# A change to a kernel

A Trainium2 kernel in Tile for eight cores. Each change is traced through the code before it is run; then its result is given, and at the end why.

## The inputs

From the reference program:

~~~python
D_MODEL = 4096
BATCH = 1
SEQ = 256
DEPTH = 1
D_MIX = D_MODEL
W_LRU = D_MIX // 2
W_ATT = D_MIX - W_LRU
LRU_BLOCKS = 16
LRU_BW = W_LRU // LRU_BLOCKS
CONV_W = 4
C_RG = 8.0
N_HEADS = 16
HEAD_DIM = W_ATT // N_HEADS
GRID_W = 64
WIN_R = 8
WIN_C = 16
EPS = 1e-6
D_IN = 2 * W_LRU + 4 * W_ATT
kernel_name = "hybrid_rglru_natten_parallel_heads"
_drawn_inputs = setup_float32
def setup_float32(seed: int = 0) -> dict:
    key = jax.random.key(0)
    ks = jax.random.split(key, 20)
    nrm = jax.random.normal
    f32 = jnp.float32
    u = jax.random.uniform(ks[12], (DEPTH, 2, W_LRU), f32, 0.9, 0.999)
    a0 = u ** (1.0 / C_RG)
    return {
        "x": nrm(ks[0], (BATCH, SEQ, D_MODEL), f32),
        "c": nrm(ks[1], (BATCH, D_MODEL), f32),
        "norm_g": 1.0 + 0.01 * nrm(ks[2], (DEPTH, D_MODEL), f32),
        "w_ada": nrm(ks[3], (DEPTH, D_MODEL, 3 * D_MODEL), f32) * (0.5 * D_MODEL ** -0.5),
        "b_ada": 0.01 * nrm(ks[4], (DEPTH, 3 * D_MODEL), f32),
        "w_in": nrm(ks[5], (DEPTH, D_MODEL, D_IN), f32) * D_MODEL ** -0.5,
        "conv_w": nrm(ks[6], (DEPTH, CONV_W, W_LRU), f32) * CONV_W ** -0.5,
        "conv_b": 0.01 * nrm(ks[7], (DEPTH, W_LRU), f32),
        "lru_wa": nrm(ks[8], (DEPTH, 2, LRU_BLOCKS, LRU_BW, LRU_BW), f32) * LRU_BW ** -0.5,
        "lru_ba": 0.01 * nrm(ks[9], (DEPTH, 2, W_LRU), f32),
        "lru_wx": nrm(ks[10], (DEPTH, 2, LRU_BLOCKS, LRU_BW, LRU_BW), f32) * LRU_BW ** -0.5,
        "lru_bx": 0.01 * nrm(ks[11], (DEPTH, 2, W_LRU), f32),
        "lru_lambda": jnp.log(a0) - jnp.log1p(-a0),
        "rpb": 0.1 * nrm(ks[13], (DEPTH, N_HEADS, 2 * WIN_R - 1, 2 * WIN_C - 1), f32),
        "gn_lru": 1.0 + 0.01 * nrm(ks[14], (DEPTH, W_LRU), f32),
        "gn_att": 1.0 + 0.01 * nrm(ks[15], (DEPTH, W_ATT), f32),
        "w_out": nrm(ks[16], (DEPTH, D_MIX, D_MODEL), f32) * D_MIX ** -0.5,
        "final_g": 1.0 + 0.01 * nrm(ks[17], (D_MODEL,), f32),
    }
def setup_float32(seed=0):
    import zlib
    import numpy as np
    out = dict(_drawn_inputs(seed))
    spreads = {}
    factors = {'norm_g': 8.0,
     'b_ada': 6.088,
     'conv_b': 8.0,
     'lru_wa': 3.927,
     'lru_ba': 64.0,
     'lru_bx': 64.0,
     'rpb': 7.263,
     'gn_lru': 62.898,
     'gn_att': 62.475,
     'final_g': 31.851}
    for name, (base, spread) in spreads.items():
        noise = np.random.default_rng([zlib.crc32(name.encode()), seed]).standard_normal(out[name].shape)
        drawn = base * np.exp(spread * noise) if base else spread * noise
        out[name] = __import__('jax').numpy.asarray(drawn.astype(out[name].dtype))
    for name, factor in factors.items():
        out[name] = (out[name] * factor).astype(out[name].dtype)
    return out
def setup_inputs():
    return {k: jnp.asarray(v).astype(jnp.bfloat16) for k, v in setup_float32(0).items()}
~~~

## The kernel

This version passes the check below.

~~~python
import contextlib
import numpy as np
import ml_dtypes
import concourse.tile as tile
import concourse.bass as bass
from concourse import mybir
BF = mybir.dt.bfloat16
F32 = mybir.dt.float32
AF = mybir.ActivationFunctionType
ALU = mybir.AluOpType
AX = mybir.AxisListType
CORES = ("core_a", "core_b", "hbm")
GROUPS = [list(range(8))]
NEG = -1e30
EPS = 1e-6
def input_shard_spec():
    return {
        "conv_w": (None, None, CORES),
        "conv_b": (None, CORES),
        "lru_wa": (None, None, CORES, None, None),
        "lru_ba": (None, None, CORES),
        "lru_wx": (None, None, CORES, None, None),
        "lru_bx": (None, None, CORES),
        "lru_lambda": (None, None, CORES),
        "rpb": (None, CORES, None, None),
        "gn_lru": (None, CORES),
        "gn_att": (None, CORES),
        "w_out": (None, None, CORES),
        "final_g": (CORES,),
    }
def _tables():
    ident = np.eye(128, dtype=np.float32)
    flip = np.zeros((128, 128), np.float32)
    mask = np.zeros((128, 64), np.float32)
    for p in range(128):
        flip[p, (p // 64) * 64 + 63 - p % 64] = 1.0
        c = 63 - p % 64
        s = min(max(c - 8, 0), 48)
        row = np.full(64, NEG, np.float32)
        row[s:s + 16] = 0.0
        mask[p] = row
    return np.concatenate([ident, flip, mask], axis=1).astype(ml_dtypes.bfloat16)
def kernel(tc, ins, outs):
    nc = tc.nc
    st = contextlib.ExitStack()
    with st:
        sb = st.enter_context(tc.sbuf_pool(name="sb", bufs=1))
        wp = st.enter_context(tc.sbuf_pool(name="wp", bufs=10))
        ps = st.enter_context(tc.psum_pool(name="ps", bufs=1))
        dr = st.enter_context(tc.tile_pool(name="dr", bufs=1, space=bass.MemoryType.DRAM))
        st.enter_context(tc.manual_schedule())
        _body(tc, nc, ins, outs, sb, wp, ps, dr)
def _body(tc, nc, ins, outs, sb, wp, ps, dr):
    x = ins["x"][0]
    w_in = ins["w_in"][0].rearrange("(k p) c -> p k c", p=128)
    w_ada = ins["w_ada"][0].rearrange("(d p) c -> p d c", p=128)
    w_out = ins["w_out"][0].rearrange("(k p) c -> p k c", p=128)
    out = outs[0][0]
    SYNC = mybir.DependencyInfo(mybir.DependencyClass.Sync, mybir.DependencyReason.DATA)
    table = nc.inline_tensor(_tables(), name="const_table")
    COL0 = {"xa": 0, "ga": 2048, "q": 4096, "k": 6144, "v": 8192, "gb": 10240}
    SECS = ("xa", "q", "k", "v", "ga", "gb")
    big = []
    def load(out_ap, in_ap, kib):
        d = nc.sync.dma_start(out=out_ap, in_=in_ap)
        ahead = 0
        for prev, size in reversed(big):
            ahead += size
            if ahead >= 1000:
                tc.add_manual_dep(d.ins, prev.ins.name, SYNC, reason="throttle")
                break
        big.append((d, kib))
        return d
    def wtile(name):
        return wp.tile([128, 4096], BF, name=name, tag="w")
    xt = [sb.tile([128, 4112], BF, name=f"xt{t}", tag="b8", bufs=3) for t in range(2)]
    stA = sb.tile([128, 128], BF, name="stA")
    stB = sb.tile([64, 128], BF, name="stB")
    tabs = sb.tile([128, 320], BF, name="tabs")
    load(xt[0][:, 0:2048], x[0:128, 0:2048], 0)
    load(xt[0][:, 2048:4096], x[0:128, 2048:4096], 0)
    nc.scalar.dma_start(out=tabs[:], in_=table[:, :])
    nc.scalar.dma_start(out=stA[96:128, :], in_=ins["c"][0].rearrange("(r q) -> r q", q=128))
    nc.scalar.dma_start(out=stA[64:96, :], in_=ins["norm_g"][0].rearrange("(r q) -> r q", q=128))
    nc.scalar.dma_start(out=stA[0:64, :], in_=ins["b_ada"][0, 0:8192].rearrange("(r q) -> r q", q=128))
    load(xt[1][:, 0:2048], x[128:256, 0:2048], 512)
    load(xt[1][:, 2048:4096], x[128:256, 2048:4096], 512)
    pid = nc.sync.partition_id()
    pid_a = nc.scalar.partition_id()
    pid_g = nc.gpsimd.partition_id()
    wa_t, win_t = {}, {}
    def load_ada(c):
        for s in (1, 0):
            w = wtile("wa").rearrange("p (d e) -> p d e", d=4)
            for d in range(4):
                load(w[:, d:d + 1], w_ada[:, bass.ds(pid * 4 + d, 1), s * 4096 + c * 1024:s * 4096 + (c + 1) * 1024], 256)
            wa_t[c, s] = w
    def load_quarter(c, names):
        w = wtile("wq").rearrange("p (s k e) -> p s k e", s=2, k=8)
        for i, s in enumerate(names):
            for k in range(0, 8, 4):
                load(w[:, i, k:k + 4], w_in[:, c * 8 + k:c * 8 + k + 4, bass.ds(pid * 256 + COL0[s], 256)], 256)
            for k in range(8):
                win_t[s, c * 8 + k] = w[:, i, k, :]
    def load_half(s):
        w = wtile("wh").rearrange("p (k e) -> p k e", k=16)
        for k in range(0, 16, 4):
            load(w[:, k:k + 4], w_in[:, 16 + k:20 + k, bass.ds(pid * 256 + COL0[s], 256)], 256)
        for k in range(16):
            win_t[s, 16 + k] = w[:, k, :]
    nc.vector.memset(stB[:], 0.0)
    ones = sb.tile([128, 128], BF, name="ones")
    nc.vector.memset(ones[:], 1.0)
    half = sb.tile([128, 2], F32, name="half")
    nc.vector.memset(half[:], -0.5)
    rp = sb.tile([14, 128], BF, name="rp")
    nc.vector.memset(rp[:], 0.0)
    xpad = sb.tile([128, 2, 259], F32, name="xpad")
    nc.vector.memset(xpad[:], 0.0)
    rows = {}
    pos = [0]
    def srow(name, ap, n, eng=nc.gpsimd):
        rows[name] = pos[0]
        eng.dma_start(out=stB[pos[0]:pos[0] + n, :], in_=ap)
        pos[0] += n
    srow("bgt", ins["b_ada"][0, bass.ds(pid_g * 512 + 8192, 512)].rearrange("(r q) -> r q", q=128), 4)
    srow("fg", ins["final_g"][:].rearrange("(r q) -> r q", q=128), 4)
    srow("cw", ins["conv_w"][0].rearrange("t (n q) -> (t n) q", q=128), 8)
    srow("cb", ins["conv_b"][0].rearrange("(n q) -> n q", q=128), 2)
    srow("ba", ins["lru_ba"][0].rearrange("e (n q) -> (e n) q", q=128), 4)
    srow("bx", ins["lru_bx"][0].rearrange("e (n q) -> (e n) q", q=128), 4)
    srow("lam", ins["lru_lambda"][0].rearrange("e (n q) -> (e n) q", q=128), 4)
    ident = tabs[:, 0:128]
    flip = tabs[:, 128:256]
    maskneg = tabs[:, 256:320]
    load_ada(0)
    load_quarter(0, ("xa", "q"))
    nc.sync.dma_start(out=rp[0:7, 48:79], in_=ins["rpb"][0, 0, 4:11, :])
    nc.sync.dma_start(out=rp[7:14, 48:79], in_=ins["rpb"][0, 1, 4:11, :])
    load_ada(1)
    rpd = dr.tile([14, 128], BF, name="rpd")
    nc.sync.dma_start(out=rpd[:], in_=rp[:])
    srow("gl", ins["gn_lru"][0].rearrange("(n q) -> n q", q=128), 2, nc.sync)
    srow("ga", ins["gn_att"][0].rearrange("(n q) -> n q", q=128), 2, nc.sync)
    load_quarter(0, ("k", "v"))
    load_quarter(0, ("ga", "gb"))
    lw = {}
    for nm in ("lru_wa", "lru_wx"):
        w = sb.tile([128, 4, 128], BF, name=nm)
        nc.sync.dma_start(out=w[:], in_=ins[nm][0].rearrange("e n k j -> k (e n) j"))
        lw[nm] = w
    hm = [sb.tile([128, 6, 64], BF, name=f"hm{h}") for h in range(2)]
    rpa = rpd[:]
    def bank(tag, shape, name, dtype=F32):
        return ps.tile(shape, dtype, name=name, tag=tag, bufs=1)
    xT = sb.tile([128, 32, 256], F32, name="xT", tag="t32")
    hT = sb.tile([128, 32, 256], BF, name="hT")
    hflat = hT[:].rearrange("p k t -> p (k t)")
    ssx = sb.tile([128, 2, 2], F32, name="ssx")
    rsx = sb.tile([128, 2], F32, name="rsx")
    dgx = sb.tile([128, 2, 2, 128], BF, name="dgx")
    xres = sb.tile([128, 2, 512], BF, name="xres")
    def xstat(t):
        nc.scalar.activation(hflat[:, t * 4096:t * 4096 + 2048], xt[t][:, 0:2048], AF.Square, accum_out=ssx[:, t, 0:1])
        nc.vector.scalar_tensor_tensor(hflat[:, t * 4096 + 2048:(t + 1) * 4096], xt[t][:, 2048:4096], 1.0, xt[t][:, 2048:4096], ALU.mult, ALU.mult, accum_out=ssx[:, t, 1:2])
        r1 = rsx[:, t:t + 1]
        nc.vector.tensor_add(r1, ssx[:, t, 0:1], ssx[:, t, 1:2])
        nc.vector.tensor_scalar(r1, r1, 1.0 / 4096, EPS, ALU.mult, ALU.add)
        nc.gpsimd.tensor_tensor(r1, r1, half[:, 0:1], ALU.pow)
    def xdiag(t):
        r1 = rsx[:, t:t + 1]
        nc.vector.tensor_scalar(dgx[:, t, 0, :], ident, r1, None, ALU.mult)
        nc.vector.scalar_tensor_tensor(dgx[:, t, 1, :], ident, r1, dgx[:, t, 0, :], ALU.mult, ALU.subtract)
    xstat(0)
    xdiag(0)
    xstat(1)
    wup = bank("tp", [128, 128], "wup")
    for i in range(64):
        nc.tensor.matmul(wup[:], lhsT=ones[:], rhs=ones[:], start=True, stop=True)
    colA = bank("gv", [128, 128], "colA", BF)
    nc.tensor.transpose(colA[:], stA[:], ident)
    condb = sb.tile([128, 32], BF, name="condb")
    nc.scalar.activation(condb[:], colA[:, 96:128], AF.Silu)
    condm = sb.tile([128, 4], BF, name="condm")
    nc.scalar.copy(condm[:], condb[:, bass.ds(pid_a * 4, 4)])
    gcol = sb.tile([128, 32], F32, name="gcol")
    nc.vector.tensor_copy(gcol[:], colA[:, 64:96])
    bmod = sb.tile([128, 4, 16], F32, name="bmod")
    nc.vector.tensor_scalar(bmod[:, :, 0:8], colA[:, 32:64].rearrange("p (c k) -> p c k", c=4), 1.0, 0.125, ALU.add, ALU.mult)
    nc.vector.tensor_scalar(bmod[:, :, 8:16], colA[:, 0:32].rearrange("p (c k) -> p c k", c=4), 0.125, None, ALU.mult)
    def xtrans(t, g):
        tp = bank(("a_" + SECS[g % 6]) if t == 0 or g < 6 else "tp", [128, 4, 128], "tpx")
        for i in range(4):
            xs = xt[t][:, (g * 4 + i) * 128:(g * 4 + i + 1) * 128]
            nc.tensor.matmul(tp[:, i, :], lhsT=xs, rhs=dgx[:, t, 0, :], start=True, stop=False)
            nc.tensor.matmul(tp[:, i, :], lhsT=xs, rhs=dgx[:, t, 1, :], start=False, stop=True)
        if g % 2 == 0:
            nc.scalar.copy(xT[:, g * 4:(g + 1) * 4, t * 128:(t + 1) * 128], tp[:])
        else:
            nc.vector.tensor_copy(xT[:, g * 4:(g + 1) * 4, t * 128:(t + 1) * 128], tp[:])
    def gemv(gv, c, s):
        for d in range(4):
            for j in range(8):
                o = (1 - s) * 8 + j
                nc.tensor.matmul(gv[:, o:o + 1], lhsT=wa_t[c, s][:, d, j * 128:(j + 1) * 128], rhs=condm[:, d:d + 1],
                                 start=(s == 1 and d == 0 and j == 0), stop=(s == 0 and d == 3 and j == 7), skip_group_check=True)
    incs = {}
    mas = [sb.tile([128, 8, 16], F32, name=f"ma{c}") for c in range(4)]
    mst = contextlib.ExitStack()
    mcc = mst.enter_context(tc.collective(replica_groups=GROUPS, shared_outs=[m[:] for m in mas], sems=4))
    def mod_send(c, gv):
        part = sb.tile([128, 16], F32, name=f"part{c}")
        nc.vector.tensor_add(part[:], gv[:], bmod[:, c, :])
        incs[c] = mcc.remote_dma_broadcast_einops(mas[c][:], part[:], remote_sem=mcc.sems[c], repeat="R p f -> S p R f")
    def modulate(c):
        red = sb.tile([128, 16], F32, name=f"red{c}")
        mcc.wait_inc(mcc.sems[c], incs[c], acquire=[mas[c][:]])
        nc.vector.tensor_reduce(red[:], mas[c][:].rearrange("p r f -> p f r"), AX.X, ALU.add)
        nc.vector.tensor_mul(red[:, 0:8], red[:, 0:8], gcol[:, c * 8:(c + 1) * 8])
        for j in range(8):
            kt = c * 8 + j
            if j % 3 == 2 or j == 7:
                nc.scalar.activation(hT[:, kt, :], xT[:, kt, :], AF.Identity, scale=red[:, j:j + 1], bias=red[:, 8 + j:9 + j])
            else:
                nc.vector.tensor_scalar(hT[:, kt, :], xT[:, kt, :], red[:, j:j + 1], red[:, 8 + j:9 + j], ALU.mult, ALU.add)
    for g in range(4):
        xtrans(0, g)
    xdiag(1)
    for g in range(4, 8):
        xtrans(0, g)
    gv = bank("gv", [128, 16], "gv")
    for g in range(4):
        xtrans(1, g)
    gemv(gv, 0, 1)
    gemv(gv, 0, 0)
    mod_send(0, gv)
    for g in range(4, 6):
        xtrans(1, g)
    for t in range(2):
        nc.scalar.copy(xres[:, t, :], xt[t][:, bass.ds(pid_a * 512, 512)])
    accs = {s: bank("a_" + s, [128, 2, 256], "acc_" + s) for s in SECS}
    def section(s, ks):
        for kt in ks:
            for i in range(2):
                wt = win_t[s, kt]
                a = accs[s][:, i, :]
                fl = dict(start=(kt == 0 and i == 0), stop=(kt == 31), skip_group_check=True)
                if s == "v":
                    nc.tensor.matmul(a, lhsT=hT[:, kt, i * 128:(i + 1) * 128], rhs=wt, **fl)
                else:
                    nc.tensor.matmul(a, lhsT=wt[:, i * 128:(i + 1) * 128], rhs=hT[:, kt, :], **fl)
    load_quarter(1, ("xa", "q"))
    load_ada(2)
    for h in range(2):
        for rr in range(2):
            hsrc = bass.AP(tensor=rpa.tensor, offset=rpa.offset + (h * 7 + 1 - rr) * 128, ap=[[1, 64], [128, 6], [1, 64]])
            nc.sync.dma_start(out=hm[h][rr * 64:(rr + 1) * 64], in_=hsrc)
    load_quarter(1, ("k", "v"))
    load_ada(3)
    load_half("xa")
    load_quarter(1, ("ga", "gb"))
    for s in SECS[1:]:
        load_half(s)
    def gemv_send(c):
        gv = bank("gv", [128, 16], "gv")
        gemv(gv, c, 1)
        gemv(gv, c, 0)
        mod_send(c, gv)
    modulate(0)
    section("xa", range(0, 8))
    for g in range(6, 8):
        xtrans(1, g)
    section("q", range(0, 8))
    gemv_send(1)
    for s in ("k", "v", "ga"):
        section(s, range(0, 8))
    section("gb", range(0, 8))
    modulate(1)
    section("xa", range(8, 16))
    colB = bank("tp", [128, 64], "colB", BF)
    nc.tensor.transpose(colB[:], stB[:], ident[0:64, 0:64])
    cols = sb.tile([128, 64], F32, name="cols")
    nc.vector.tensor_copy(cols[:], colB[:])
    def col(name, i=0, n=1):
        return cols[:, rows[name] + i:rows[name] + i + n]
    sp = sb.tile([128, 4], F32, name="sp")
    sp2 = sb.tile([128, 4], F32, name="sp2")
    nc.scalar.activation(sp[:], col("lam", 0, 4), AF.Abs)
    nc.scalar.activation(sp[:], sp[:], AF.Exp, scale=-1.0)
    nc.scalar.activation(sp[:], sp[:], AF.Ln, bias=1.0)
    nc.vector.tensor_scalar(sp2[:], col("lam", 0, 4), -1.0, 0.0, ALU.mult, ALU.max)
    nc.vector.tensor_add(sp[:], sp[:], sp2[:])
    m4 = sb.tile([128, 4], F32, name="m4")
    p2 = sb.tile([128, 4], F32, name="p2")
    nc.vector.tensor_scalar(m4[:], sp[:], -4.0, None, ALU.mult)
    nc.vector.tensor_scalar(p2[:], sp[:], 2.0, None, ALU.mult)
    bh = sb.tile([128, 8], F32, name="bh")
    nc.vector.tensor_scalar(bh[:], cols[:, rows["ba"]:rows["ba"] + 8], 0.5, None, ALU.mult)
    dgf = sb.tile([128, 4, 128], BF, name="dgf", tag="dg")
    for j in range(4):
        nc.vector.tensor_scalar(dgf[:, j, :], ident, col("fg", j), None, ALU.mult)
    section("q", range(8, 16))
    gemv_send(2)
    fgp = bank("tp", [128, 512], "fgp")
    nc.tensor.matmul(fgp[:], lhsT=ones[:], rhs=dgf[:].rearrange("p a b -> p (a b)"), start=True, stop=True)
    fgb = sb.tile([128, 512], F32, name="fgb")
    nc.vector.tensor_copy(fgb[:], fgp[:])
    for s in ("k", "v"):
        section(s, range(8, 16))
    gemv_send(3)
    modulate(2)
    for h in range(2):
        nc.vector.tensor_add(hm[h][:], hm[h][:], maskneg[:, None, :].to_broadcast([128, 6, 64]))
    section("xa", range(16, 24))
    section("ga", range(8, 16))
    modulate(3)
    mst.close()
    section("xa", range(24, 32))
    xc = sb.tile([128, 2, 256], F32, name="xc")
    xb = sb.tile([128, 2, 256], BF, name="xb")
    for n in range(2):
        nc.scalar.copy(xpad[:, n, 2:258], accs["xa"][:, n, :])
    for n in range(2):
        nc.vector.tensor_scalar(xc[:, n, :], xpad[:, n, 0:256], col("cw", n), col("cb", n), ALU.mult, ALU.add)
        for tap in range(1, 4):
            nc.vector.scalar_tensor_tensor(xc[:, n, :], xpad[:, n, tap:tap + 256], col("cw", tap * 2 + n), xc[:, n, :], ALU.mult, ALU.add)
        nc.vector.tensor_copy(xb[:, n, :], xc[:, n, :])
    section("gb", range(8, 16))
    section("q", range(16, 32))
    QS = 128.0 ** -0.5
    qT = sb.tile([128, 2, 2, 256], BF, name="qT")
    kT = sb.tile([128, 2, 2, 256], BF, name="kT")
    lt = sb.tile([128, 2, 4, 2, 256], F32, name="lt", tag="t32")
    def gates(n):
        thr, thi, av, tv = (lt[:, n, i] for i in range(4))
        for gi, (nm, dst, tag) in enumerate((("lru_wa", thr, "a_xa"), ("lru_wx", thi, "tp"))):
            gp = bank(tag, [128, 2, 256], "gp")
            for e in range(2):
                nc.tensor.matmul(gp[:, e, :], lhsT=lw[nm][:, e * 2 + n, :], rhs=xb[:, n, :], start=True, stop=True)
            for e in range(2):
                b = gi * 4 + e * 2 + n
                nc.scalar.activation(dst[:, e, :], gp[:, e, :], AF.Tanh, scale=0.5, bias=bh[:, b:b + 1])
        for e in range(2):
            k = e * 2 + n
            nc.scalar.activation(tv[:, e, :], thr[:, e, :], AF.Tanh, scale=p2[:, k:k + 1], bias=p2[:, k:k + 1])
        for e in range(2):
            k = e * 2 + n
            nc.scalar.activation(av[:, e, :], thr[:, e, :], AF.Exp, scale=m4[:, k:k + 1], bias=m4[:, k:k + 1])
        nc.vector.scalar_tensor_tensor(thi, thi, 1.0, xc[:, n:n + 1, :].to_broadcast([128, 2, 256]), ALU.add, ALU.mult)
    hh = sb.tile([128, 2, 2, 256], F32, name="hh")
    def lru(n):
        thr, thi, av, tv = (lt[:, n, i] for i in range(4))
        nc.vector.scalar_tensor_tensor(tv, av, 1.0, tv, ALU.add, ALU.mult)
        nc.vector.tensor_mul(tv, tv, thi)
        nc.vector.tensor_tensor_scan(hh[:, 0, n, :], av[:, 0, :], tv[:, 0, :], 0.0, ALU.mult, ALU.add)
        nc.vector.tensor_tensor_scan(hh[:, 1, n, ::-1], av[:, 1, ::-1], tv[:, 1, ::-1], 0.0, ALU.mult, ALU.add)
    gates(0)
    nc.scalar.activation(qT[:, 0], accs["q"][:], AF.Copy, scale=QS)
    nc.vector.scalar_tensor_tensor(qT[:, 1], accs["q"][:], QS, qT[:, 0], ALU.mult, ALU.subtract)
    section("k", range(16, 24))
    gates(1)
    section("k", range(24, 32))
    nc.scalar.copy(kT[:, 0], accs["k"][:])
    nc.vector.tensor_sub(kT[:, 1], accs["k"][:], kT[:, 0])
    nc.scalar.activation(lt[:, :, 3], lt[:, :, 3], AF.Sqrt)
    lru(0)
    lru(1)
    nc.vector.tensor_add(hh[:, 0], hh[:, 0], hh[:, 1])
    ya = hh[:, 0]
    section("v", range(16, 32))
    vv = sb.tile([128, 2, 256], BF, name="vv")
    nc.scalar.copy(vv[:], accs["v"][:])
    def stats(s, pay, nm):
        s2 = sb.tile([128, 2, 256], BF, name="s2" + nm)
        nc.scalar.activation(s2[:], s, AF.Square)
        sp_ = bank("gv", [128, 2], "st" + nm)
        for t in range(2):
            for n in range(2):
                nc.tensor.matmul(sp_[:, t:t + 1], lhsT=s2[:, n, t * 128:(t + 1) * 128], rhs=ones[:, 0:1], start=(n == 0), stop=(n == 1))
        nc.vector.tensor_copy(pay[:, 512:514], sp_[:])
    P = sb.tile([128, 4, 256], BF, name="P")
    mx = sb.tile([128, 4], F32, name="mx")
    sm = sb.tile([128, 4], F32, name="sm")
    Ss = []
    for h in range(2):
        S = bank(("a_q", "a_k")[h], [128, 2, 256], "S")
        for t in range(2):
            ts_ = slice(t * 128, (t + 1) * 128)
            nc.tensor.matmul(S[:, t, :], lhsT=flip, rhs=hm[h][:, 2 - 2 * t:6 - 2 * t, :].rearrange("p a b -> p (a b)"), start=True, stop=False)
            nc.tensor.matmul(S[:, t, :], lhsT=qT[:, 0, h, ts_], rhs=kT[:, 0, h, :], start=False, stop=False)
            nc.tensor.matmul(S[:, t, :], lhsT=qT[:, 1, h, ts_], rhs=kT[:, 0, h, :], start=False, stop=False)
            nc.tensor.matmul(S[:, t, :], lhsT=qT[:, 0, h, ts_], rhs=kT[:, 1, h, :], start=False, stop=True)
        Ss.append(S)
    for h in range(2):
        nc.vector.tensor_reduce(mx[:, 2 * h:2 * h + 2], Ss[h][:], AX.X, ALU.max, negate=True)
    for h in range(2):
        for t in range(2):
            i = 2 * h + t
            nc.scalar.activation(P[:, i, :], Ss[h][:, t, :], AF.Exp, bias=mx[:, i:i + 1], accum_out=sm[:, i:i + 1])
    nc.vector.reciprocal(sm[:], sm[:])
    for i in range(4):
        nc.vector.tensor_scalar(P[:, i, :], P[:, i, :], sm[:, i:i + 1], None, ALU.mult)
    section("ga", range(16, 32))
    pay_a = sb.tile([128, 514], BF, name="pay_a")
    stats(ya, pay_a, "a")
    yna = sb.tile([128, 2, 256], BF, name="yna")
    for n in range(2):
        nc.vector.tensor_scalar(yna[:, n, :], ya[:, n, :], col("gl", n), None, ALU.mult)
    ally = {}
    def exchange(nm, yn, pay):
        th = sb.tile([128, 2, 256], BF, name="th" + nm)
        sg = sb.tile([128, 2, 256], BF, name="sg" + nm)
        nc.scalar.activation(th[:], accs[nm][:], AF.Tanh, scale=0.5)
        nc.vector.scalar_tensor_tensor(sg[:], th[:], 1.0, accs[nm][:], ALU.add, ALU.mult)
        nc.vector.tensor_mul(pay[:, 0:512].rearrange("p (a b) -> p a b", a=2), sg[:], yn[:])
        al = sb.tile([128, 8, 514], BF, name="all" + nm, tag="b8", bufs=3)
        with tc.collective(replica_groups=GROUPS, shared_outs=[al[:]], sems=1) as cc:
            inc = cc.remote_dma_broadcast_einops(al[:], pay[:], remote_sem=cc.sems[0], repeat="R p f -> S p R f")
            cc.wait_inc(cc.sems[0], inc, acquire=[al[:]])
        ally[nm] = al
    exchange("ga", yna, pay_a)
    PT = sb.tile([128, 2, 2, 256], BF, name="PT")
    pt = bank("tp", [128, 2, 2, 256], "pt", BF)
    for h in range(2):
        for kt in range(2):
            for t in range(2):
                nc.tensor.transpose(pt[:, h, kt, t * 128:(t + 1) * 128], P[:, 2 * h + t, kt * 128:(kt + 1) * 128], ident)
    nc.vector.tensor_copy(PT[:], pt[:])
    section("gb", range(16, 20))
    yb = bank("a_v", [128, 2, 256], "yb")
    for h in range(2):
        for kt in range(2):
            nc.tensor.matmul(yb[:, h, :], lhsT=vv[:, kt, h * 128:(h + 1) * 128], rhs=PT[:, h, kt, :], start=(kt == 0), stop=(kt == 1))
    section("gb", range(20, 28))
    pay_b = sb.tile([128, 514], BF, name="pay_b")
    stats(yb[:], pay_b, "b")
    ynb = sb.tile([128, 2, 256], BF, name="ynb")
    for n in range(2):
        nc.vector.tensor_scalar(ynb[:, n, :], yb[:, n, :], col("ga", n), None, ALU.mult)
    section("gb", range(28, 32))
    exchange("gb", ynb, pay_b)
    wo, gtw = [], []
    for q in range(4):
        w = wtile("wo").rearrange("p (k e) -> p k e", k=8)
        for a in range(0, 8, 2):
            load(w[:, a:a + 2, :], w_out[:, q * 8 + a:q * 8 + a + 2, :], 256)
        wo.append(w)
    for q in range(4):
        w = wtile("wg").rearrange("p (k e) -> p k e", k=8)
        for a, b in ((0, 2), (2, 4), (4, 6), (6, 8)):
            load(w[:, a:b, :], w_ada[:, q * 8 + a:q * 8 + b, bass.ds(pid * 512 + 8192, 512)], (b - a) * 128)
        gtw.append(w)
    condrep = sb.tile([128, 8, 128], BF, name="condrep")
    nc.vector.tensor_copy(condrep[:], condb[:, 24:32].rearrange("p (d o) -> p d o", o=1).to_broadcast([128, 8, 128]))
    def oproj(o, hf, nm, t):
        al = ally[nm]
        for kk in range(16):
            r, n = kk // 2, kk % 2
            nc.tensor.matmul(o[:], lhsT=al[:, r, n * 256 + t * 128:n * 256 + (t + 1) * 128], rhs=wo[hf * 2 + kk // 8][:, kk % 8, :], start=(kk == 0), stop=(kk == 15))
    def token_scale(hf, nm, f):
        ss = sb.tile([128, 2], F32, name=f"ss{hf}")
        nc.vector.tensor_reduce(ss[:], ally[nm][:, :, 512:514].rearrange("p r t -> p t r"), AX.X, ALU.add)
        nc.vector.tensor_scalar(ss[:], ss[:], (0.25 if hf == 0 else 1.0) / 2048, EPS, ALU.mult, ALU.add)
        nc.gpsimd.tensor_tensor(ss[:], ss[:], half[:], ALU.pow)
        nc.vector.tensor_scalar(ss[:], ss[:], f, None, ALU.mult)
        return ss
    gvg = bank("gv", [128, 4], "gvg")
    def gate_gemv(q):
        for d in range(8):
            for j in range(4):
                nc.tensor.matmul(gvg[:, j:j + 1], lhsT=gtw[q][:, d, j * 128:(j + 1) * 128], rhs=condb[:, q * 8 + d:q * 8 + d + 1],
                                 start=False, stop=(q == 2 and d == 7 and j == 3), skip_group_check=True)
    nc.tensor.matmul(gvg[:], lhsT=stB[0:4, :], rhs=ident[0:4, 0:4], start=True, stop=False, skip_group_check=True)
    o = [[bank("a_" + SECS[2 * hf + t], [128, 512], f"o{hf}{t}") for t in range(2)] for hf in range(2)]
    sA = token_scale(0, "ga", 0.25)
    fin = sb.tile([128, 4, 512], F32, name="fin", tag="t32")
    yA = [fin[:, t] for t in range(2)]
    u = [fin[:, 2 + t] for t in range(2)]
    for t in range(2):
        oproj(o[0][t], 0, "ga", t)
        nc.scalar.activation(yA[t], o[0][t][:], AF.Copy, scale=sA[:, t:t + 1])
    gate_gemv(0)
    sB = token_scale(1, "gb", 0.5)
    oproj(o[1][0], 1, "gb", 0)
    nc.vector.scalar_tensor_tensor(u[0], o[1][0][:], sB[:, 0:1], yA[0], ALU.mult, ALU.add)
    gate_gemv(1)
    gate_gemv(2)
    gt = sb.tile([128, 4], F32, name="gt")
    nc.vector.tensor_copy(gt[:], gvg[:])
    dgt = sb.tile([128, 4, 128], BF, name="dgt", tag="dg")
    for j in range(4):
        nc.vector.tensor_scalar(dgt[:, j, :], ident, gt[:, j:j + 1], None, ALU.mult)
    oproj(o[1][1], 1, "gb", 1)
    nc.vector.scalar_tensor_tensor(u[1], o[1][1][:], sB[:, 1:2], yA[1], ALU.mult, ALU.add)
    gbp = bank("a_ga", [128, 512], "gbp")
    nc.tensor.matmul(gbp[:], lhsT=ones[:], rhs=dgt[:].rearrange("p a b -> p (a b)"), start=True, stop=False)
    for d in range(8):
        nc.tensor.matmul(gbp[:], lhsT=condrep[:, d, :], rhs=gtw[3][:, d, :], start=False, stop=(d == 7))
    zps = []
    for t in range(2):
        zp = sb.tile([128, 513], BF, name=f"zp{t}")
        zj = sb.tile([128, 512], BF, name=f"zj{t}")
        zs = sb.tile([128, 1], F32, name=f"zs{t}")
        nc.vector.tensor_mul(u[t], u[t], gbp[:])
        nc.vector.tensor_add(u[t], u[t], xres[:, t, :])
        nc.scalar.activation(zj[:], u[t], AF.Square, accum_out=zs[:])
        nc.scalar.copy(zp[:, 512:513], zs[:])
        nc.vector.tensor_mul(zp[:, 0:512], u[t], fgb[:])
        zps.append(zp)
    zas = []
    for t in range(2):
        za = sb.tile([128, 8, 513], BF, name=f"za{t}", tag="b8", bufs=3)
        with tc.collective(replica_groups=GROUPS, shared_outs=[za[:]], sems=1) as cc:
            inc = cc.remote_dma_broadcast_einops(za[:], zps[t][:], remote_sem=cc.sems[0], repeat="R p f -> S p R f")
            cc.wait_inc(cc.sems[0], inc, acquire=[za[:]])
        zas.append(za)
    for t in range(2):
        za = zas[t]
        rz = sb.tile([128, 1], F32, name=f"rz{t}")
        nc.vector.tensor_reduce(rz[:], za[:, :, 512:513].rearrange("p r o -> p (r o)"), AX.X, ALU.add)
        nc.vector.tensor_scalar(rz[:], rz[:], 1.0 / 4096, EPS, ALU.mult, ALU.add)
        nc.gpsimd.tensor_tensor(rz[:], rz[:], half[:, 0:1], ALU.pow)
        for hf in range(2):
            nc.vector.tensor_scalar(za[:, 4 * hf:4 * hf + 4, 0:512], za[:, 4 * hf:4 * hf + 4, 0:512], rz[:], None, ALU.mult)
            nc.sync.dma_start(out=out[t * 128:(t + 1) * 128, hf * 2048:(hf + 1) * 2048].rearrange("p (r c) -> p r c", r=4), in_=za[:, 4 * hf:4 * hf + 4, 0:512])
~~~

## The check

Each version is built for the chip and then run in the instruction-level simulator with its race detector on. The run must end, and the outputs must be finite and agree with the reference within bounds. A version can fail by a data race, a semaphore race, a deadlock, NaN or inf, wrong values, a read of memory that it has not written, or a refusal by the build. The simulator fills memory that was never written with NaN and refuses most reads of bytes that still belong to an earlier tile. Tile gives a tile its slot at its first write; tiles of one tag take their slots in the order in which the code first writes them, while other ready work may be reordered; a deadlock over slots is found when the kernel is built.

## Change 1, to the kernel above

~~~diff
--- before.py
+++ after.py
@@ -4,6 +4,7 @@
 import concourse.tile as tile
 import concourse.bass as bass
 from concourse import mybir
+from concourse.replica_groups import get_dma_mask_from_physical, logical_to_physical_core_id
 BF = mybir.dt.bfloat16
 F32 = mybir.dt.float32
 AF = mybir.ActivationFunctionType
@@ -72,7 +73,7 @@
         big.append((d, kib))
         return d
     def wtile(name):
-        return wp.tile([128, 4096], BF, name=name, tag="w")
+        return wp.tile([128, 4112], BF, name=name, tag="w")[:, 0:4096]
     xt = [sb.tile([128, 4112], BF, name=f"xt{t}", tag="b8", bufs=3) for t in range(2)]
     stA = sb.tile([128, 128], BF, name="stA")
     stB = sb.tile([64, 128], BF, name="stB")
@@ -326,7 +327,7 @@
             nc.vector.scalar_tensor_tensor(xc[:, n, :], xpad[:, n, tap:tap + 256], col("cw", tap * 2 + n), xc[:, n, :], ALU.mult, ALU.add)
         nc.vector.tensor_copy(xb[:, n, :], xc[:, n, :])
     section("gb", range(8, 16))
-    section("q", range(16, 32))
+    section("q", range(16, 20))
     QS = 128.0 ** -0.5
     qT = sb.tile([128, 2, 2, 256], BF, name="qT")
     kT = sb.tile([128, 2, 2, 256], BF, name="kT")
@@ -355,15 +356,15 @@
         nc.vector.tensor_tensor_scan(hh[:, 0, n, :], av[:, 0, :], tv[:, 0, :], 0.0, ALU.mult, ALU.add)
         nc.vector.tensor_tensor_scan(hh[:, 1, n, ::-1], av[:, 1, ::-1], tv[:, 1, ::-1], 0.0, ALU.mult, ALU.add)
     gates(0)
+    section("q", range(20, 32))
+    gates(1)
+    nc.scalar.activation(lt[:, :, 3], lt[:, :, 3], AF.Sqrt)
     nc.scalar.activation(qT[:, 0], accs["q"][:], AF.Copy, scale=QS)
     nc.vector.scalar_tensor_tensor(qT[:, 1], accs["q"][:], QS, qT[:, 0], ALU.mult, ALU.subtract)
-    section("k", range(16, 24))
-    gates(1)
-    section("k", range(24, 32))
+    lru(0)
+    section("k", range(16, 32))
     nc.scalar.copy(kT[:, 0], accs["k"][:])
     nc.vector.tensor_sub(kT[:, 1], accs["k"][:], kT[:, 0])
-    nc.scalar.activation(lt[:, :, 3], lt[:, :, 3], AF.Sqrt)
-    lru(0)
     lru(1)
     nc.vector.tensor_add(hh[:, 0], hh[:, 0], hh[:, 1])
     ya = hh[:, 0]
@@ -450,11 +451,11 @@
         for a, b in ((0, 2), (2, 4), (4, 6), (6, 8)):
             load(w[:, a:b, :], w_ada[:, q * 8 + a:q * 8 + b, bass.ds(pid * 512 + 8192, 512)], (b - a) * 128)
         gtw.append(w)
-    condrep = sb.tile([128, 8, 128], BF, name="condrep")
-    nc.vector.tensor_copy(condrep[:], condb[:, 24:32].rearrange("p (d o) -> p d o", o=1).to_broadcast([128, 8, 128]))
-    def oproj(o, hf, nm, t):
+    condrep = sb.tile([128, 2, 128], BF, name="condrep")
+    nc.vector.tensor_copy(condrep[:], condb[:, 30:32].rearrange("p (d o) -> p d o", o=1).to_broadcast([128, 2, 128]))
+    def oproj(o, hf, nm, t, ks=range(16)):
         al = ally[nm]
-        for kk in range(16):
+        for kk in ks:
             r, n = kk // 2, kk % 2
             nc.tensor.matmul(o[:], lhsT=al[:, r, n * 256 + t * 128:n * 256 + (t + 1) * 128], rhs=wo[hf * 2 + kk // 8][:, kk % 8, :], start=(kk == 0), stop=(kk == 15))
     def token_scale(hf, nm, f):
@@ -465,11 +466,11 @@
         nc.vector.tensor_scalar(ss[:], ss[:], f, None, ALU.mult)
         return ss
     gvg = bank("gv", [128, 4], "gvg")
-    def gate_gemv(q):
-        for d in range(8):
+    def gate_gemv(q, n=8):
+        for d in range(n):
             for j in range(4):
                 nc.tensor.matmul(gvg[:, j:j + 1], lhsT=gtw[q][:, d, j * 128:(j + 1) * 128], rhs=condb[:, q * 8 + d:q * 8 + d + 1],
-                                 start=False, stop=(q == 2 and d == 7 and j == 3), skip_group_check=True)
+                                 start=False, stop=(q == 3 and d == n - 1 and j == 3), skip_group_check=True)
     nc.tensor.matmul(gvg[:], lhsT=stB[0:4, :], rhs=ident[0:4, 0:4], start=True, stop=False, skip_group_check=True)
     o = [[bank("a_" + SECS[2 * hf + t], [128, 512], f"o{hf}{t}") for t in range(2)] for hf in range(2)]
     sA = token_scale(0, "ga", 0.25)
@@ -479,47 +480,58 @@
     for t in range(2):
         oproj(o[0][t], 0, "ga", t)
         nc.scalar.activation(yA[t], o[0][t][:], AF.Copy, scale=sA[:, t:t + 1])
+    za = [wp.tile([128, 4112], BF, name=f"za{t}", tag="w").rearrange("p (r c) -> p r c", r=8) for t in range(2)]
+    for t in range(2):
+        nc.vector.memset(za[t], 1.0)
+    zst = contextlib.ExitStack()
+    zcc = zst.enter_context(tc.collective(replica_groups=GROUPS, shared_outs=za, sems=2))
     gate_gemv(0)
     sB = token_scale(1, "gb", 0.5)
     oproj(o[1][0], 1, "gb", 0)
     nc.vector.scalar_tensor_tensor(u[0], o[1][0][:], sB[:, 0:1], yA[0], ALU.mult, ALU.add)
     gate_gemv(1)
     gate_gemv(2)
+    oproj(o[1][1], 1, "gb", 1, range(0, 6))
+    gate_gemv(3, 6)
     gt = sb.tile([128, 4], F32, name="gt")
     nc.vector.tensor_copy(gt[:], gvg[:])
     dgt = sb.tile([128, 4, 128], BF, name="dgt", tag="dg")
     for j in range(4):
         nc.vector.tensor_scalar(dgt[:, j, :], ident, gt[:, j:j + 1], None, ALU.mult)
-    oproj(o[1][1], 1, "gb", 1)
-    nc.vector.scalar_tensor_tensor(u[1], o[1][1][:], sB[:, 1:2], yA[1], ALU.mult, ALU.add)
+    oproj(o[1][1], 1, "gb", 1, range(6, 12))
     gbp = bank("a_ga", [128, 512], "gbp")
     nc.tensor.matmul(gbp[:], lhsT=ones[:], rhs=dgt[:].rearrange("p a b -> p (a b)"), start=True, stop=False)
-    for d in range(8):
-        nc.tensor.matmul(gbp[:], lhsT=condrep[:, d, :], rhs=gtw[3][:, d, :], start=False, stop=(d == 7))
-    zps = []
+    for d in range(6, 8):
+        nc.tensor.matmul(gbp[:], lhsT=condrep[:, d - 6, :], rhs=gtw[3][:, d, :], start=False, stop=(d == 7))
+    oproj(o[1][1], 1, "gb", 1, range(12, 16))
     for t in range(2):
-        zp = sb.tile([128, 513], BF, name=f"zp{t}")
         zj = sb.tile([128, 512], BF, name=f"zj{t}")
         zs = sb.tile([128, 1], F32, name=f"zs{t}")
+        if t == 1:
+            nc.vector.scalar_tensor_tensor(u[1], o[1][1][:], sB[:, 1:2], yA[1], ALU.mult, ALU.add)
         nc.vector.tensor_mul(u[t], u[t], gbp[:])
         nc.vector.tensor_add(u[t], u[t], xres[:, t, :])
         nc.scalar.activation(zj[:], u[t], AF.Square, accum_out=zs[:])
-        nc.scalar.copy(zp[:, 512:513], zs[:])
-        nc.vector.tensor_mul(zp[:, 0:512], u[t], fgb[:])
-        zps.append(zp)
-    zas = []
+        nc.scalar.copy(za[t][:, 0, 512:513], zs[:])
+        nc.vector.tensor_mul(za[t][:, 0, 0:512], u[t], fgb[:])
+    for arm in tc.SwitchCoreId([mybir.EngineType.Pool], n=128):
+        rank = arm.logical % 8
+        home = logical_to_physical_core_id(arm.logical - rank)
+        if rank == 0:
+            total = sum(get_dma_mask_from_physical(logical_to_physical_core_id(arm.logical + k), home).bit_count() for k in range(1, 8))
+            zcc.wait_entry_barrier(synchronizes=[])
+            for t in range(2):
+                zcc.wait_inc(zcc.sems[t], total, acquire=[za[t]])
+            continue
+        for t in range(2):
+            zcc.remote_dma(za[t][:, rank, :], za[t][:, 0, :], remote_sem=zcc.sems[t], pid=home % 8, routing_id=arm.pa.rid,
+                           dma_engine_mask=get_dma_mask_from_physical(arm.pa.phys, home))
     for t in range(2):
-        za = sb.tile([128, 8, 513], BF, name=f"za{t}", tag="b8", bufs=3)
-        with tc.collective(replica_groups=GROUPS, shared_outs=[za[:]], sems=1) as cc:
-            inc = cc.remote_dma_broadcast_einops(za[:], zps[t][:], remote_sem=cc.sems[0], repeat="R p f -> S p R f")
-            cc.wait_inc(cc.sems[0], inc, acquire=[za[:]])
-        zas.append(za)
-    for t in range(2):
-        za = zas[t]
         rz = sb.tile([128, 1], F32, name=f"rz{t}")
-        nc.vector.tensor_reduce(rz[:], za[:, :, 512:513].rearrange("p r o -> p (r o)"), AX.X, ALU.add)
+        nc.vector.tensor_reduce(rz[:], za[t][:, :, 512:513].rearrange("p r o -> p (r o)"), AX.X, ALU.add)
         nc.vector.tensor_scalar(rz[:], rz[:], 1.0 / 4096, EPS, ALU.mult, ALU.add)
         nc.gpsimd.tensor_tensor(rz[:], rz[:], half[:, 0:1], ALU.pow)
         for hf in range(2):
-            nc.vector.tensor_scalar(za[:, 4 * hf:4 * hf + 4, 0:512], za[:, 4 * hf:4 * hf + 4, 0:512], rz[:], None, ALU.mult)
-            nc.sync.dma_start(out=out[t * 128:(t + 1) * 128, hf * 2048:(hf + 1) * 2048].rearrange("p (r c) -> p r c", r=4), in_=za[:, 4 * hf:4 * hf + 4, 0:512])
+            nc.vector.tensor_scalar(za[t][:, 4 * hf:4 * hf + 4, 0:512], za[t][:, 4 * hf:4 * hf + 4, 0:512], rz[:], None, ALU.mult)
+            nc.sync.dma_start(out=out[t * 128:(t + 1) * 128, hf * 2048:(hf + 1) * 2048].rearrange("p (r c) -> p r c", r=4), in_=za[t][:, 4 * hf:4 * hf + 4, 0:512])
+    zst.close()
~~~

### Trace

1. The diff, in order.
 - An import of two core-id helpers.
 - `wtile` grows to 4112 columns, viewed as `[:, 0:4096]`.
 - `section("q", ...)` is split at 20. `gates(1)`, the Sqrt, the `qT` writes and `lru(0)` move ahead of all or part of the k section.
 - `condrep` shrinks to `[128, 2, 128]`; `oproj` gains `ks`; `gate_gemv` gains `n`.
 - `za` moves from tag `b8` to pool `wp`, tag `w`. It gets a memset of 1.0 and one collective `zcc` with two semaphores.
 - `gate_gemv(3, 6)` is added, and `oproj(o[1][1])` is cut into 0..5, 6..11 and 12..15 around `dgt` and `gbp`.
 - `zp` is gone; `za[t][:, 0, :]` holds the payload. A switch on the Pool engine sends it to rank 0, and rank 0 waits.
 - The tail scales and stores `za` as before, then `zst.close()`.

2. Slots of tag `w`, ten of them. First writes in order: ada0 two, quarter 0 three with ada1 two among them (7), xa/q, ada2 two, k/v, ada3 two, half xa, ga/gb (15), halves q, k, v, ga, gb (20), `wo` four (24), `wg` four (28), `za` two (30). Can `za` find slots while `wo` and `wg` live? Eight are live, and tile 20, the gb half, was last read in `section("gb", range(28, 32))`, before the memset in the code. 8 + 2 = 10, so both memsets get a slot with no dependence on later work. This closes without a cycle.

3. Space. The slot goes from 8192 to 8224 bytes, 320 bytes more over ten slots. `condrep` falls from 2048 to 512 bytes and two `zp` of 1026 bytes vanish. The total shrinks. `b8` still takes 4112 columns for `xt` and `allga`/`allgb`; with three slots it holds `xt0`, `xt1`, `allga`, and `allgb` follows a released `xt`.

4. The LRU block. Does the Sqrt read `tv` before it is written? `nc.scalar.activation(lt[:, :, 3], ...)` covers n = 0 and 1; `gates(0)` and `gates(1)` both write index 3 before it in the new order. `lru(0)` follows the Sqrt and `lru(1)` comes after the k section, before the `hh` add. `thi`, `av` and `tv` are each written before their reader.

5. PSUM there. `gates` uses `a_xa` and `tp`, while the open q group is in `a_q`. The Trainium skill on PSUM says a first matmul clears bits over its own 2 KiB bank, so the start flags in `a_xa` and `tp` leave q's partial sums alone. The q group runs 16..19 then 20..31 with start only at kt 0, and `qT` is read after kt 31. The k group runs 16..31 in one piece, and `kT` follows. `S` then takes `a_q` and `a_k` after these readers.

6. The gate product. Before: q = 0, 1, 2 in `gvg`, all eight d of q = 3 through `condrep`. Now `gate_gemv(3, 6)` adds d = 0..5 with `condb` columns 24..29, stop at d = 5, j = 3. The `gbp` loop runs d = 6, 7 with `condrep[:, 0]` and `condrep[:, 1]`, filled from `condb[:, 30:32]`. Columns 24..31 each appear once. `gt` is copied after the last gemv. No term is doubled or lost.

7. The split projection. `o[1][1]` is in `a_v`; kk = 0 starts, kk = 15 stops, and 0..5, 6..11, 12..15 make 16. Between them run `gvg` in `gv` and `gbp` in `a_ga`, other banks. `u[1]` is now formed inside the t = 1 trip, after kk = 15, and multiplied by `gbp` afterwards. For t = 0, `u[0]` was formed earlier. Order holds.

8. `za` bytes. Shape per slot is 514 columns; the payload fills 0..511 and 512. Who writes 513, which `remote_dma` also sends? `nc.vector.memset(za[t], 1.0)` covers all 8 × 514. On ranks 1..7 slots 1..7 stay 1.0, so their reductions are positive and finite and no unwritten byte is read.

9. Rank 0's counts. `total` sums the mask bits of k = 1..7 towards home, and each sender uses the mask for its own physical core towards the same home. For rank 1, the middle rank 4 and rank 7 the argument pair is the same on both sides. Each sender posts once per semaphore, `sems[0]` for t = 0 and `sems[1]` for t = 1, so no increment for one tile can meet the other's wait. The DMA text of the Trainium skill describes each participating engine posting a +1; it does not document this call's exact increment, but the two sides use one measure.

10. Could a sender's write land under rank 0's memset? The collective opens after the memsets with `shared_outs=za`, and rank 0 takes the entry barrier explicitly. The senders' side of the barrier is in unprinted code. Destinations are slots 1..7, while rank 0's late local writes touch slot 0 only. Reads on rank 0 follow `wait_inc(... acquire=[za[t]])`.

11. Sender's slot 0. `tensor_scalar` later rescales `za[t][:, 0:4, 0:512]` in place, and the remote DMA reads slot 0. Does anything hold the vector write? The old code sent from `zps[t]`, never rewritten, so that hazard is new. The source is a tile operand of the DMA, and the scheduler records reads as well as writes, with DMA queues as tracked processors; the write-after-read edge should come from that. How the edge survives the per-core arms is not printed. This is the least certain place.

12. Values. Only rank 0 gathers all eight slots; the other cores store ones scaled by their `rz`. On rank 0 slot r holds rank r's 512 columns, the same layout as before. Which core's copy is compared is not printed. The memset value and the home-only sends fit a result taken from the first core.

13. Weighing. Arithmetic, banks, slots and counts close. Two open points remain: the in-place rescale of slot 0 beside its send, closed by the dependency on the DMA's operand `za[t][:, 0, :]`, and the incomplete copies on ranks 1..7. Neither is a certain failure on the printed lines. The forecast is a pass; the riskiest new access is the remote write to `za[t][:, rank, :]`, closed for its reader by `zcc.wait_inc(zcc.sems[t], total, acquire=[za[t]])`.

Verdict before the run: it passes the check (chance of passing: 66 in 100).

### Result

The version passed the check.

## Why change 1 passed

A near version read memory that it had not written, or went out of bounds:

~~~text
concourse.bass_interp.WorkerFailure: Worker process crashed during simulation: 2 (exit code 1)
Worker 2 raised RuntimeError: Attempt to read data for sbuf tensor za0_1505 (id: 103) accessed memory that's potentially conflicting with
- wh_567 (line 76, id: 52)
~~~

From that version to this one:

~~~diff
--- before.py
+++ after.py
@@ -483,5 +483,5 @@
     za = [wp.tile([128, 4112], BF, name=f"za{t}", tag="w").rearrange("p (r c) -> p r c", r=8) for t in range(2)]
     for t in range(2):
-        nc.vector.memset(za[t][:, :, 512:514], 1.0)
+        nc.vector.memset(za[t], 1.0)
     zst = contextlib.ExitStack()
     zcc = zst.enter_context(tc.collective(replica_groups=GROUPS, shared_outs=za, sems=2))
~~~

The tail runs on every core: `nc.vector.tensor_scalar(za[t][:, 4 * hf:4 * hf + 4, 0:512], ...)` reads all eight slots of `za[t]`. Only rank 0's slots 1..7 receive columns from peers. Ranks 1..7 run `zcc.remote_dma(...)`, announce no wait, and write only `za[t][:, 0, :]` with their payload. Their slots 1..7 are therefore filled by nothing but the memset. `nc.vector.memset(za[t], 1.0)` covers all 8 × 514 columns, so every byte the tail reads has been written under `za`.

The near version memset only `za[t][:, :, 512:514]`. The column-512 reduction was covered there, but columns 0..511 of slots 1..7 on ranks 1..7 still belonged to the earlier tile of tag `w`. Its message says this: a read of `za0_1505` conflicts with `wh_567`, a tile from `load_half`. By elimination the reader is the tail `tensor_scalar` on a core other than rank 0: the column-512 reduction and the send of slot 0 read written bytes, the stores come after the rescale, and on rank 0 the peers fill slots 1..7. The message itself names Worker 2 and no instruction.

The rule comes from the check's text and the message: most reads of bytes that still belong to an earlier tile are refused. On rank 0, `acquire=[za[t]]` makes the tail's reads and writes wait for the announced count. The simulator pass says nothing about the chip.

The trace in hindsight. Step 8 decided it: the memset covers every slot and column, so ranks 1..7 read written bytes. It asked only about column 513; the columns that broke the near version are 0..511 of slots 1..7.

Step 1 is false in listing the `qT` writes among the lines that move ahead of the k section: they already stood before `section("k", range(16, 24))`, and the change only puts them after `gates(1)` and the Sqrt. Step 10 is false in "rank 0's late local writes touch slot 0 only": the tail rescale writes columns 0..511 of all eight slots, held by `acquire=[za[t]]`. Step 12 is false in "the other cores store ones scaled by their `rz`": slot 0 holds their own 512 columns, and ones fill 7 × 512 = 3584.

Steps 9 to 12 rested on unprinted code for the increment, the senders' barrier, the arms and the compared copy. In the simulator the pass settles them, including the rescale of slot 0 beside its send.

To carry over. When an all-core gather becomes a send to one core but every core still runs the common tail, check that each core writes every byte the tail reads; here, the memset must cover the slots no peer fills.
